# A change to a kernel

A Trainium2 kernel in Tile. Each change is traced through the code before it is run; then its result is given, and at the end why.

## The inputs

From the reference program:

~~~python
D_MODEL = 1024
BATCH = 1
SEQ = 256
DEPTH = 1
HEAD_DIM = 64
RWKV_HEADS = 8
RWKV_WIDTH = RWKV_HEADS * HEAD_DIM
MOBA_HEADS = 8
MOBA_WIDTH = MOBA_HEADS * HEAD_DIM
DECAY_LORA = 64
AAA_LORA = 64
GATE_LORA = 160
MOBA_BLOCK = 256
MOBA_TOPK = 3
Q_CHUNK = 64
ROT_DIM = HEAD_DIM // 4
ROPE_THETA = 500000.0
D_FF = 2816
CONV_WIDTH = 3
NORM_EPS = 1e-6
GN_EPS = 64e-5
N_BRANCH = 2
RWKV_IN = 3 * RWKV_WIDTH + DECAY_LORA + AAA_LORA + GATE_LORA
MOBA_IN = 3 * MOBA_WIDTH
GATE_IN = N_BRANCH * D_MODEL
IN_COLS = RWKV_IN + MOBA_IN + GATE_IN
kernel_name = 'hybrid_rwkv7_moba_convffn_block'
_drawn_inputs = setup_inputs
def setup_inputs(seed: int = 0) -> dict:
    key = jax.random.key(seed)
    ks = iter(jax.random.split(key, 32))
    L = DEPTH
    f32 = jnp.float32
    def nrm(shape, scale):
        return jax.random.normal(next(ks), shape, f32) * scale
    def unif(shape, lo, hi):
        return jax.random.uniform(next(ks), shape, f32, lo, hi)
    x = nrm((BATCH, SEQ, D_MODEL), 1.0)
    positions = jnp.broadcast_to(jnp.arange(SEQ, dtype=jnp.int32), (BATCH, SEQ))
    return {
        'x': x,
        'positions': positions,
        'norm1_g': 1.0 + nrm((L, D_MODEL), 0.02),
        'w_in': nrm((L, D_MODEL, IN_COLS), D_MODEL ** -0.5),
        'rwkv_mu': unif((L, RWKV_IN), 0.0, 1.0),
        'w_decay_up': nrm((L, DECAY_LORA, RWKV_WIDTH), 0.5 * DECAY_LORA ** -0.5),
        'decay_bias': unif((L, RWKV_WIDTH), -6.5, -1.5),
        'w_aaa_up': nrm((L, AAA_LORA, RWKV_WIDTH), 0.5 * AAA_LORA ** -0.5),
        'aaa_bias': nrm((L, RWKV_WIDTH), 0.1),
        'w_gate_up': nrm((L, GATE_LORA, RWKV_WIDTH), GATE_LORA ** -0.5),
        'rwkv_k_k': 0.85 + nrm((L, RWKV_WIDTH), 0.05),
        'rwkv_k_a': 1.0 + nrm((L, RWKV_WIDTH), 0.05),
        'rwkv_r_k': nrm((L, RWKV_HEADS, HEAD_DIM), 0.1),
        'rwkv_ln_g': 1.0 + nrm((L, RWKV_WIDTH), 0.02),
        'rwkv_ln_b': nrm((L, RWKV_WIDTH), 0.02),
        'q_norm_g': 1.0 + nrm((L, HEAD_DIM), 0.02),
        'k_norm_g': 1.0 + nrm((L, HEAD_DIM), 0.02),
        'w_branch_a': nrm((L, RWKV_WIDTH, D_MODEL), RWKV_WIDTH ** -0.5),
        'w_branch_b': nrm((L, MOBA_WIDTH, D_MODEL), MOBA_WIDTH ** -0.5),
        'w_out': nrm((L, D_MODEL, D_MODEL), D_MODEL ** -0.5),
        'norm2_g': 1.0 + nrm((L, D_MODEL), 0.02),
        'w_ffn_up': nrm((L, D_MODEL, 2 * D_FF), D_MODEL ** -0.5),
        'ffn_conv_w': nrm((L, CONV_WIDTH, D_FF), CONV_WIDTH ** -0.5),
        'ffn_conv_b': nrm((L, D_FF), 0.02),
        'w_ffn_down': nrm((L, D_FF, D_MODEL), D_FF ** -0.5),
    }
def setup_inputs(seed=0):
    import zlib
    import numpy as np
    out = dict(_drawn_inputs(seed))
    spreads = {}
    factors = {'norm1_g': 3.945,
     'w_decay_up': 8.0,
     'aaa_bias': 4.131,
     'rwkv_k_k': 30.566,
     'rwkv_k_a': 2.938,
     'rwkv_ln_g': 60.685,
     'rwkv_ln_b': 57.073,
     'q_norm_g': 29.251,
     'k_norm_g': 28.695,
     'norm2_g': 11.317,
     'ffn_conv_b': 16.134}
    for name, (base, spread) in spreads.items():
        noise = np.random.default_rng([zlib.crc32(name.encode()), seed]).standard_normal(out[name].shape)
        drawn = base * np.exp(spread * noise) if base else spread * noise
        out[name] = jnp.asarray(drawn.astype(out[name].dtype))
    for name, factor in factors.items():
        out[name] = (out[name] * factor).astype(out[name].dtype)
    return out
~~~

## The kernel

This version passes the check below. Parts that the changes do not touch are left out, as marked.

~~~python
import math
from contextlib import ExitStack
import numpy as np
import concourse.bass as bass
import concourse.tile as tile
from concourse import mybir
F32 = mybir.dt.float32
F32R = mybir.dt.float32r
I32 = mybir.dt.int32
AF = mybir.ActivationFunctionType
OP = mybir.AluOpType
AX = mybir.AxisListType
PSUM = bass.MemoryType.PSUM
DRAM = bass.MemoryType.DRAM
S = 256
D = 1024
H = 8
N = 64
CW = 512
DFF = 2816
RWKV_IN = 1824
MOBA0 = RWKV_IN
GATE0 = RWKV_IN + 3 * CW
ROT = 16
HALF = 8
NORM_EPS = 1e-6
GN_EPS = 64e-5
SLACK = {"chain": 1.7, "att": 1.4, "lv1": 2.5, "gn": 2.0}
DEC = math.exp(-0.5)
NEG = -3.0e38
def body(tc, x, positions, norm1_g, w_in, rwkv_mu, w_decay_up, decay_bias, w_aaa_up,
# ... lines 32 to 36 left out
    with ctx:
        cst = ctx.enter_context(tc.tile_pool(name="cst", bufs=1))
        wp = ctx.enter_context(tc.tile_pool(name="wp", bufs=1))
        sb = ctx.enter_context(tc.tile_pool(name="sb", bufs=1))
        ps = ctx.enter_context(tc.tile_pool(name="ps", bufs=1, space=PSUM))
        dr = ctx.enter_context(tc.tile_pool(name="dr", bufs=1, space=DRAM))
        joined = [False]
        NB4, NRAW, NHI, NLO = 10, 4, 4, 3
        def b8(name, shape):
            return sb.tile(shape, F32, name=name, tag="b8", bufs=5)
        def b4(name, shape=(128, 4, 256), dt=F32):
            return sb.tile(list(shape), dt, name=name, tag="b4", bufs=NB4)
        def by(name, shape=(128, 4, 256), dt=F32):
            return cst.tile(list(shape), dt, name=name, tag="by", bufs=4)
        def t1(name, shape=(128, 256), dt=F32):
            return sb.tile(list(shape), dt, name=name, tag="c1", bufs=8)
        def b2(name, shape, dt=F32):
            return sb.tile(shape, dt, name=name, tag="b2", bufs=9)
        def acc(name="acc"):
            return ps.tile([128, 512], F32, name=name, tag="acc", bufs=3)
        def chp(name="ch"):
            return ps.tile([128, 512], F32, name=name, tag="ch", bufs=3)
        def atp(name="at"):
            return ps.tile([128, 512], F32, name=name, tag="at", bufs=2)
        xr = x.rearrange("b s d -> (b s) d")
        def load_x(eng):
            xs = []
            for t in range(2):
                xt = b4("x").rearrange("p a b -> p (a b)")
                for cs in (slice(0, 512), slice(512, 1024)):
                    eng[t].dma_start(xt[:, cs], xr[t * 128:(t + 1) * 128, cs])
                xs.append(xt)
            return xs
        def rows(ap, n):
            return ap.rearrange("o d -> (o d)").rearrange("(n c) -> n c", c=128)
        p0 = t1("p0", (8, 128))
        p1 = t1("p1", (43, 128))
        p2 = t1("p2", (96, 128))
        mu1 = rwkv_mu[0]
        rk1 = r_k[0].rearrange("h n -> (h n)").rearrange("(n c) -> n c", c=128)
        x_sb = load_x((nc.sync, nc.sync))
        nc.scalar.dma_start(p0, rows(norm1_g, 8))
        first_low = []
        AR = b8("AR", [128, 16, 2, 64])
        ones = cst.tile([128, 512], mybir.dt.bfloat16, name="ones")
        jp = t1("jp", (128, 128), I32)
        jl = t1("jl", (128, 2, 64), I32)
        ident = cst.tile([128, 128], F32, name="ident")
        eps1 = cst.tile([128, 2], F32, name="eps1")
        warm = cst.tile([128, 1], F32, name="warm")
        gmask = cst.tile([128, 128], F32, name="gmask")
        bones = cst.tile([128, 128], F32, name="bones")
        rowf = cst.tile([128, 1], F32, name="rowf")
        cmask = cst.tile([128, 128], F32, name="cmask")
        rst = cst.tile([128, 4 * S], mybir.dt.bfloat16, name="rst")
        def late_consts():
            pool.memset(rst, 1.0)
            pool.memset(rst.rearrange("p (c i) -> p c i", i=64)[:, :, 0:1], 0.0)
            pool.memset(wgu[0:96, 1], 0.0)
            pool.memset(bones, 0.0)
            for q in range(2):
                pool.memset(bones[64 * q:64 * q + 64, 64 * q:64 * q + 64], 1.0)
            pool.tensor_scalar(gmask[:, 0:64], jl[:, 0], 0.0, None, op0=OP.is_gt)
            pool.tensor_scalar(gmask[:, 64:128], jl[:, 1], 0.0, None, op0=OP.is_ge)
            pool.tensor_scalar(cmask, jp, 0.0, NEG, op0=OP.is_gt, op1=OP.mult)
        def masks():
            dve.tensor_reduce(rowf, ident.rearrange("p (a b c) -> p a b c", a=4, b=2)[:, :, 1, :],
                              axis=AX.XY, op=OP.add)
        par = cst.tile([128, 51], F32, name="par")
        cpar = cst.tile([128, 96], F32, name="cpar")
        G1, MU, DB, AB, KK_, KA, RK, LG, LB = 0, 8, 23, 27, 31, 35, 39, 43, 47
        omm = cst.tile([128, 15], F32, name="omm")
        omka = cst.tile([128, 4], F32, name="omka")
        pts = []
        def params_turned():
            pe.transpose(pts[0][:, 0:43], p1, ident[:43, :43])
        def late_params():
            pt = pts[0]
            dve.tensor_copy(par[:, 8:51], pt[:, 0:43])
            dve.tensor_scalar(omm, par[:, MU:MU + 15], -1.0, 1.0, op0=OP.mult, op1=OP.add)
            dve.tensor_scalar(omka, par[:, KA:KA + 4], -1.0, 1.0, op0=OP.mult, op1=OP.add)
        def mlp_params():
            pt = atp("pt")
            pe.transpose(pt[:, 0:96], p2, ident[:96, :96])
            dve.tensor_copy(cpar, pt[:, 0:96])
        def col(i):
            return par[:, i:i + 1]
        wdu = cst.tile([128, CW], F32, name="wdu")
        wgu = cst.tile([128, 2, CW], F32, name="wgu")
        gqk = cst.tile([128, 2, 64], F32, name="gqk")
        posi = sb.tile([128, 2], I32, name="posi")
        loads, at_ = [], 0
        for r, n in ((mu1[0:1792].rearrange("(n c) -> n c", c=128), 14),
                     (mu1[1696:1824].rearrange("(n c) -> n c", c=128), 1),
                     (rows(decay_bias, 4), 4), (rows(aaa_bias, 4), 4), (rows(k_k, 4), 4), (rows(k_a, 4), 4),
                     (rk1, 4), (rows(ln_g, 4), 4), (rows(ln_b, 4), 4)):
            loads.append((p1[at_:at_ + n], r))
            at_ += n
        loads += [(wdu[0:64], w_decay_up[0]), (wdu[64:128], w_aaa_up[0]),
                  (wgu[:, 0], w_gate_up[0, 0:128]), (wgu[96:128, 1], w_gate_up[0, 128:160])]
        for i, g in enumerate((q_norm_g, k_norm_g)):
            loads.append((gqk[:, i], bass.AP(tensor=g.tensor, offset=g.offset, ap=[[0, 128], [1, 64]])))
        loads.append((posi, positions[0].rearrange("(t p) -> p t", p=128)))
        loads += [(p2[0:66], conv_w[0].rearrange("w (n c) -> (w n) c", c=128)), (p2[66:88], rows(conv_b, 22)),
                  (p2[88:96], rows(norm2_g, 8))]
        def small_loads(n):
            for _ in range(n):
                nc.gpsimd.dma_start(*loads.pop(0))
        last_exp, last_tanh = [], []
        trig = cst.tile([128, 2, 2, HALF], F32, name="trig")
        def rope_tables():
            ang = sb.tile([128, 2, 2, HALF], F32, name="ang")
            posf = sb.tile([128, 2], F32, name="posf")
            dve.tensor_copy(posf, posi)
            inv = sb.tile([128, HALF], F32, name="inv")
# ... lines 152 to 156 left out
            turns = sb.tile([128, 2, 2, HALF], F32, name="turns")
            MAGIC = 12582912.0
# ... lines 159 to 168 left out
            dve.tensor_scalar(ang[:, 1], ang[:, 1], math.pi / 2, None, op0=OP.add)
            dve.tensor_scalar(ang, ang, 3.1415925, -3.1415925, op0=OP.min, op1=OP.max)
            with tc.issue_after(last_exp[-1]):
                act.activation(trig, ang, AF.Sin)
        queue, raws, halves, ready = [], [], [], []
        skipped = [0]
        def load_next(first=False, early=False):
            if skipped[0]:
                skipped[0] -= 1
            elif queue:
                ap = queue.pop(0)
                k, c = ap.shape[1], ap.shape[2]
                raw = b4("raw", (128, 1024)) if early else wp.tile([128, 1024], F32, name="raw", tag="raw", bufs=NRAW)
                rv = raw[:, :k * c].rearrange("p (k c) -> p k c", k=k)
                for ks in ((slice(0, 2), slice(2, 4)) if first else (slice(0, k),)):
                    nc.sync.dma_start(rv[:, ks], ap[:, ks])
                raws.append((raw, k, c))
        nhi = [0]
        def split_hi():
            if raws:
                nhi[0] += 1
                eng = act
                raw, k, c = raws.pop(0)
                hi = wp.tile([128, 1024], F32R, name="whi", tag="whi", bufs=NHI)
                if eng is act:
                    act.copy(hi[:, :k * c], raw[:, :k * c])
                else:
                    eng.tensor_copy(hi[:, :k * c], raw[:, :k * c])
                halves.append((raw, hi, k, c))
        def split_lo(eng=dve):
            if halves:
                raw, hi, k, c = halves.pop(0)
                n = k * c
                lo = wp.tile([128, 1024], F32R, name="wlo", tag="wlo", bufs=NLO)
                eng.tensor_tensor(lo[:, :n], raw[:, :n], hi[:, :n].bitcast(F32), op=OP.subtract)
                ready.append((hi[:, :n].rearrange("p (k c) -> p k c", k=k),
                              lo[:, :n].rearrange("p (k c) -> p k c", k=k)))
                load_next()
        def weights(n=1):
            w = ready.pop(0)
            for _ in range(n):
                split_lo()
                split_hi()
            return w
        win = w_in[0].rearrange("(k p) c -> p k c", p=128)
        def run(gen):
            for _ in gen:
                pass
        def wst(o, n, xh, xl):
            nk, k0 = xh.shape[1], 0
            while k0 < nk:
                wh, wl = weights()
                kb = wh.shape[1]
                for m in range(n):
                    om, ms = o[:, m * 256:m * 256 + 256], slice(m * 128, m * 128 + 128)
                    for k in range(kb):
                        pe.matmul(om, wh[:, k, ms], xh[:, k0 + k], start=k0 + k + m == 0, stop=False,
                                  skip_group_check=True)
                        pe.matmul(om, wh[:, k, ms], xl[:, k0 + k], start=False, stop=False,
                                  skip_group_check=True)
                    for k in range(kb):
                        pe.matmul(om, wl[:, k, ms], xh[:, k0 + k], start=False,
                                  stop=k0 + k == nk - 1 and m == n - 1, skip_group_check=True)
                    yield 0.33 * kb, 0
                k0 += kb
        def xst(ps_, xh, xl, ahead=False):
            nk, k0 = xh.shape[1], 0
            kb = 1024 // ps_[0].shape[1]
            while k0 < nk:
                wh, wl = weights({nk - 2 * kb: 2, nk - kb: 0}.get(k0, 1) if ahead else 1)
                kb = wh.shape[1]
                for t in range(2):
                    ts = slice(t * 128, t * 128 + 128)
                    for k in range(kb):
                        K = k0 + k
                        pe.matmul(ps_[t], xh[:, K, ts], wh[:, k], start=K == 0, stop=False)
                        pe.matmul(ps_[t], xl[:, K, ts], wh[:, k], start=False, stop=False)
                    for k in range(kb):
                        K = k0 + k
# ... lines 248 to 254 left out
        def kh(ap, c0, n):
            kb = 1024 // n
            return [ap[:, k:k + kb, c0:c0 + n] for k in range(0, ap.shape[1], kb)]
# ... lines 258 to 267 left out
        WCUT = (0, 512, 1024)
# ... lines 269 to 275 left out
        hx = cst.tile([128, 8, 2, S], F32R, name="hx", tag="hx")
        hh, hl = hx[:, :, 0], hx[:, :, 1]
        def shift(dst, p, i):
            act.activation(dst, p, AF.Copy, scale=omm[:, i:i + 1])
            dve.scalar_tensor_tensor(dst[:, 1:S], p[:, 0:S - 1], col(MU + i), dst[:, 1:S],
                                     op0=OP.mult, op1=OP.add)
        def first_steps():
# ... lines 283 to 294 left out
            def keep_warm(n):
                for _ in range(n):
                    pe.matmul(p, ones[:, 0:128], ones, start=True, stop=True)
            keep_warm(8)
            pool.iota(jp, pattern=[[1, 128]], base=0, channel_multiplier=-1)
# ... lines 300 to 303 left out
            nc.gpsimd.dma_start(*loads.pop(4))
            act.activation(warm, eps1[:, 0:1], AF.Sqrt)
            ss = sb.tile([128, 2, 2], F32, name="ss1")
            rs = sb.tile([128, 2], F32, name="rs1")
            bk = [b("xt") for b in (chp, chp, chp, atp, atp, acc, acc)]
            def at(k):
                return bk[min(k, 6)][:, 0 if k < 7 else 256:256 if k < 7 else 512]
            for t in range(2):
                xn = [b2("xn1", [128, 512]) for _ in range(2)]
                for hf in range(2):
                    act.activation(xn[hf], x_sb[t][:, hf * 512:hf * 512 + 512], AF.Square,
                                   accum_out=ss[:, t, hf:hf + 1])
                    if hf == 0:
                        dve.tensor_scalar(ss[:, t, 0:1], ss[:, t, 0:1], 1.0 / D, NORM_EPS,
                                          op0=OP.mult, op1=OP.add)
                act.activation(rs[:, t:t + 1], ss[:, t, 1:2], AF.Sqrt, scale=1.0 / D, bias=ss[:, t, 0:1])
                dve.reciprocal(rs[:, t:t + 1], rs[:, t:t + 1])
                for hf in range(2):
                    src = x_sb[t][:, hf * 512:hf * 512 + 512]
                    if t and hf:
                        act.activation(xn[hf], src, AF.Copy, scale=rs[:, t:t + 1])
                    else:
                        for cs in ((slice(0, 256), slice(256, 512)) if t else (slice(0, 512),)):
                            dve.tensor_scalar(xn[hf][:, cs], src[:, cs], rs[:, t:t + 1], None, op0=OP.mult)
                if t == 0:
# ... lines 329 to 337 left out
            def high(k):
                if k in (1, 3):
                    dve.tensor_scalar(hh[:, k], at(k), col(G1 + k), None, op0=OP.mult)
                else:
                    act.activation(hh[:, k], at(k), AF.Copy, scale=col(G1 + k))
            def low(k):
                first_low.append(dve.scalar_tensor_tensor(hl[:, k], at(k), col(G1 + k), hh[:, k].bitcast(F32),
                                                          op0=OP.mult, op1=OP.subtract).ins)
            w = []
            for b in range(2):
                raw, k, c = raws.pop(0)
                hi = wp.tile([128, 1024], F32R, name="whi", tag="whi", bufs=NHI)
                lo = wp.tile([128, 1024], F32R, name="wlo", tag="wlo", bufs=NLO)
                w.append((raw, hi, lo))
            raw, hi, lo = w[0]
            for cs in (slice(0, 512), slice(512, 1024)):
                pool.tensor_copy(hi[:, cs], raw[:, cs])
            for k in range(8):
                high(k)
            for cs in (slice(0, 512), slice(512, 1024)):
                pool.tensor_tensor(lo[:, cs], raw[:, cs], hi[:, cs].bitcast(F32), op=OP.subtract)
            act.copy(w[1][1], w[1][0])
# ... lines 360 to 362 left out
            def first(b, lo_, xx, ks=(0, 1, 2, 3)):
                wv = w[b][lo_ + 1].rearrange("p (k c) -> p k c", k=4)
                for k in ks:
                    for m in range(2):
                        pe.matmul(p[:, m * 256:m * 256 + 256], wv[:, k, m * 128:m * 128 + 128], xx[:, 4 * b + k],
                                  start=lo_ + b + k + m == 0 and xx is hh, stop=lo_ + b + k + m == 6,
                                  skip_group_check=True)
            pts.append(atp("pt"))
            first(0, 0, hh)
            first(0, 1, hh, (0, 1))
# ... lines 373 to 383 left out
            late_consts()
            xwa = t1("xwa")
            xg = b2("xg", [128, 2, S])
            shift(xwa, p[:, 0:256], 12)
# ... lines 388 to 392 left out
        E = mybir.EngineType
        with tc.manual_schedule(engines={E.PE, E.Activation, E.DVE, E.Pool}):
            xwa, xg = first_steps()
        def proj2():
            p = acc()
            yield from wst(p, 2, hh, hl)
            return p
        def now(gen):
            while True:
                try:
                    next(gen)
                except StopIteration as e:
                    return e.value
        p = acc()
        run(wst(p, 1, hh, hl))
        shift(xg[:, 1], p[:, 0:256], 14)
        def flat(t):
            return t.rearrange("p a b -> p (a b)")
        def ch16(t):
            return t.rearrange("p a (c i) -> p (a c) i", i=64)
        def ch4(t):
            return t.rearrange("p a (c i) -> p a c i", i=64)
        def bsl(q):
            return slice(64 * (1 - q), 64 * (1 - q) + 64)
        def half(q):
            return slice(64 * q, 64 * q + 64)
        zs = {}
        done = {}
        yah = []
        PAR = ((0, half(0)), (1, half(1)))
        QA = ((0, 0), (1, 1), (0, 1), (1, 0))
        def gslot(ct, c=0):
            return 8 * (ct % 2) + 4 * (ct // 2) + c
        def proj4(nm, i0):
            z = b4("z" + nm)
            for j in range(2):
                p = yield from proj2()
                for i in range(2):
                    shift(z[:, 2 * j + i], p[:, i * 256:(i + 1) * 256], i0 + 2 * j + i)
            zs[nm] = z
        def need(nm, d):
            while nm not in d:
                yield 0, 0.5
        def chain():
            sg, av, kp = b4("sg"), b4("av"), b4("kp")
            pw = [[(chp if j else atp)() for _ in range(2)] for j in range(2)]
            for ct in range(4):
                for n, lo_ in enumerate((0, 64)):
                    pe.matmul(pw[ct // 2][n][:, ct % 2 * 256:ct % 2 * 256 + 256],
                              wdu[lo_:lo_ + 64, ct * 128:(ct + 1) * 128],
                              xwa[lo_:lo_ + 64], start=True, stop=True)
            for ct in range(4):
                for n, (dst, bi) in enumerate(((sg, DB), (av, AB))):
                    act.activation(dst[:, ct], pw[ct // 2][n][:, ct % 2 * 256:ct % 2 * 256 + 256], AF.Sigmoid,
                                   bias=col(bi + ct))
            yield 2.2, 3.0
            act.activation(xg[:, 0], xg[:, 0], AF.Sigmoid)
            act.activation(xg[:, 1], xg[:, 1], AF.Sigmoid)
            L = by("L")
            dve.tensor_tensor_scan(flat(L), rst, flat(sg), 0.0, op0=OP.mult, op1=OP.add)
            e2, e3 = sg, L
            act.activation(flat(e2), flat(L), AF.Exp, scale=-DEC)
            last_exp.append(act.activation(flat(e3), flat(L), AF.Exp, scale=DEC).ins)
            for ct in range(4):
                act.activation(kp[:, ct], av[:, ct], AF.Identity, scale=col(KA + ct),
                               bias=omka[:, ct:ct + 1])
            PC = cst.tile([128, 4, 4], F32, name="PC")
            dve.tensor_copy(PC, ch4(e2)[:, :, :, 63])
            yield 0.1, 6.0
            yield from need("k", zs)
            zk = zs["k"]
            sq = by("sq")
            for ct in range(4):
                act.activation(sq[:, ct], zk[:, ct], AF.Square, scale=col(KK_ + ct))
            yield 0, 4.5
            kk = sq
            for j in range(2):
                p = chp("pss")
                for a in range(2):
                    pe.matmul(p[:, a * 256:a * 256 + 256], bones, sq[:, 2 * j + a], start=True, stop=True)
                kj = flat(kk[:, 2 * j:2 * j + 2])
                dve.tensor_scalar(kj, p, 1e-24, None, op0=OP.max)
                last_exp.append(act.activation(kj, kj, AF.Sqrt).ins)
                dve.reciprocal(kj, kj)
            yield 0.9, 3.0
            dve.tensor_tensor(flat(kp), flat(kp), flat(zk), op=OP.mult)
            for ct in range(4):
                dve.scalar_tensor_tensor(kk[:, ct], zk[:, ct], col(KK_ + ct), kk[:, ct],
                                         op0=OP.mult, op1=OP.mult)
            KB = cst.tile([128, 2112], F32, name="KB", tag="KB")
            def kbv(q, a):
                return KB[:, 64 * q:64 * q + 2048].rearrange("p (u a i) -> p u a i", a=2, i=64)[:, :, a]
            def kb(q, u):
                return KB[half(q), 128 * u + 64 * q:128 * u + 64 * q + 128]
            dve.scalar_tensor_tensor(AR[:, :, 0, 1:64], ch16(kk)[:, :, 1:64], -1.0,
                                     ch16(e2)[:, :, 0:63], op0=OP.mult, op1=OP.mult)
            act.activation(AR[:, :, 0, 0], ch16(kk)[:, :, 0], AF.Copy, scale=-1.0)
            yield 0, 2.0
            bb = av
            dve.tensor_tensor(flat(bb), flat(kk), flat(av), op=OP.mult)
            yield 0, 1.0
            pool.tensor_tensor(kbv(0, 1), ch16(bb), ch16(e3), op=OP.mult)
            for q, hs in PAR:
                dve.tensor_tensor(kbv(q, q)[hs], ch16(kp)[hs], ch16(e3)[hs], op=OP.mult)
                yield 0, 1.0
            yield from need("r", zs)
            zr = zs["r"]
            dve.tensor_tensor(AR[:, :, 1], ch16(zr), ch16(e2), op=OP.mult)
            yield 0, 1.0
            G = [b8(f"G{q}", [128, 16, 128]) for q in range(2)]
            d1 = dr.tile([128, 256], F32, name="d1")
            d2 = dr.tile([128, 256], F32, name="d2")
            d3 = dr.tile([8, 2, 8, 256], F32, name="d3")
            Tb = sb.tile([128, 16, 16], F32, name="Tb")
            def banks(nm):
                return [[(chp if j else atp)(nm) for _ in range(2)] for j in range(2)]
            yield 0, 4.0
            KBt = [b2("KBt", [128, 4, 128]) for _ in range(3)]
            pk = [[p.rearrange("p (c a i) -> p c a i", c=2, a=4) for p in pj] for pj in banks("pk")]
            for c in range(3):
                for ct in range(4):
                    for q, hs in PAR:
                        pe.transpose(pk[c // 2][q][:, c % 2, ct], kb(q, 4 * ct + c), ident[hs, hs])
            for c in range(3):
                for q, hs in PAR:
                    act.copy(KBt[c][:, :, hs], pk[c // 2][q][:, c % 2])
            yield 1.4, 4.0
            with tc.issue_after(first_low[-1]):
                masks()
            for g in range(2):
                pg = [[p.rearrange("p (u i) -> p u i", u=4) for p in pj] for pj in banks("pgr")]
                for ct in (2 * g, 2 * g + 1):
                    for c in range(4):
                        u = 4 * ct + c
                        for q, hs in PAR:
                            pe.matmul(pg[ct % 2][q][:, c], kb(q, u), AR[hs, u].rearrange("p a i -> p (a i)"),
                                      start=True, stop=True)
                for ct in (2 * g, 2 * g + 1):
                    for q in range(2):
                        dve.tensor_tensor(G[q][:, gslot(ct):gslot(ct) + 4], pg[ct % 2][q],
                                          gmask[:, None, :].to_broadcast([128, 4, 128]), op=OP.mult)
                yield 2.1, (5.0, 0.1)[g]
            both = (nc.gpsimd, nc.sync)
            hp = ExitStack()
            hp.enter_context(tc.high_priority())
            for q, hs in PAR:
                for b in range(4):
                    q0 = bsl(q).start + 16 * b
                    r0 = (q * 4 + b) * 16
                    both[b % 2].dma_start(d1[r0:r0 + 16].rearrange("u (j i) -> j u i", j=16),
                                          G[q][q0:q0 + 16, :, 16 * b:16 * b + 16])
                nc.gpsimd.dma_start(Tb[hs], d1[hs].rearrange("u (j i) -> u j i", j=16))
            Xb = b2("Xb", [128, 2, 16, 16])
            dve.memset(Xb[:, 0], 0.0)
            dve.memset(Xb[:, 0].rearrange("p i n -> p (i n)")[:, 0:256:17], 1.0)
            tmp = b2("tmp", [128, 512])
            mid_ = sb.tile([128, 64], F32, name="mid")
            def sub(t, r, c, n, w):
                f = t.rearrange("p i n -> p (i n)")
                o = 16 * r + c
                return bass.AP(tensor=f.tensor, offset=f.offset + o * f.ap[-1][0],
                               ap=[f.ap[0], [68, n], [1, w]])
            def diag(t, r, c, nr, nc_):
                f = t.rearrange("p i n -> p (i n)")
                return bass.AP(tensor=f.tensor, offset=f.offset + 16 * r + c,
                               ap=[f.ap[0], [68, 4], [16, nr], [1, nc_]])
            def spread(v, ax, n):
                d = list(v.shape)
                return (v[:, :, :, None] if ax == 3 else v[:, :, None, :]).to_broadcast(
                    d[:2] + ([d[2], n] if ax == 3 else [n, d[2]]))
            X_ = Xb[:, 0]
            dve.tensor_copy(diag(X_, 1, 0, 3, 1)[:, :, :, 0], sub(Tb, 0, 1, 4, 3))
            for j in (1, 2):
                ni, nn = 3 - j, j + 1
# ... lines 567 to 571 left out
            for w, at_ in ((4, (0, 8)), (8, (0,))):
# ... lines 573 to 575 left out
                for a_, o in enumerate(at_):
                    dve.tensor_tensor(tv[:, a_],
                                      Tb[:, o:o + w, o + w:o + 2 * w].rearrange("p k i -> p i k")[:, :, None, :]
                                      .to_broadcast([128, w, w, w]),
                                      X_[:, o:o + w, o:o + w].rearrange("p k n -> p n k")[:, None, :, :]
                                      .to_broadcast([128, w, w, w]), op=OP.mult)
                dve.tensor_reduce(mv.rearrange("p a i n -> p (a i n)"),
                                  tv.rearrange("p a i n k -> p (a i n) k"), axis=AX.X, op=OP.add)
                for a_, o in enumerate(at_):
                    dve.tensor_tensor(tv[:, a_],
                                      X_[:, o + w:o + 2 * w, o + w:o + 2 * w][:, :, None, :]
                                      .to_broadcast([128, w, w, w]),
                                      mv[:, a_].rearrange("p k n -> p n k")[:, None, :, :]
                                      .to_broadcast([128, w, w, w]), op=OP.mult)
                for a_, o in enumerate(at_):
                    dve.tensor_reduce(X_[:, o + w:o + 2 * w, o:o + w], tv[:, a_], axis=AX.X, op=OP.add)
# ... lines 592 to 597 left out
            X = b4("X", (128, 16, 64))
# ... lines 599 to 615 left out
            VU = b8("VU", [128, 4, 2, 4, 64])
            for j in range(2):
                pv = chp("pv").rearrange("p (a q n) -> p a q n", a=4, q=2)
                for ct in range(4):
                    pe.transpose(pv[:, ct].rearrange("p q n -> p (q n)"), zv[:, ct, j * 128:j * 128 + 128], ident)
# ... lines 621 to 624 left out
            Z0 = b4("Z0", (128, 2, 4, 2, 64))
            pz = [chp("pz0").rearrange("p (c j n) -> p c j n", c=4, j=2) for _ in range(2)]
            for c in range(4):
                for j in range(2):
                    for q, a in QA:
                        ct = 2 * j + a
                        pe.matmul(pz[q][bsl(a), c, j], G[q][half(q), gslot(ct, c), 0:64],
                                  VU[half(q), c, q, ct], start=True, stop=True)
            for q in range(2):
                act.copy(Z0[:, q], pz[q])
            yield 1.4, 3.0
            bp = zr
            for ct in range(4):
                dve.scalar_tensor_tensor(bp[:, ct], zr[:, ct], col(RK + ct), kp[:, ct],
                                         op0=OP.mult, op1=OP.mult)
            bon = zr
            A1 = b4("A1")
            for j in range(2):
                p, pg = (chp(), chp("pg")) if j else (atp(), atp("pg"))
                for i in range(2):
                    ct = 2 * j + i
                    cs, os = slice(ct * 128, ct * 128 + 128), slice(i * 256, i * 256 + 256)
                    pe.matmul(p[:, os], bones, bp[:, ct], start=True, stop=True)
                    pe.matmul(pg[:, os], wgu[:, 0, cs], xg[:, 0], start=True, stop=False)
                    pe.matmul(pg[:, os], wgu[:, 1, cs], xg[:, 1], start=False, stop=True)
                yield 2.7, 0.2
                dve.tensor_tensor(bon[:, 2 * j:2 * j + 2].rearrange("p a b -> p (a b)"), p,
                                  zv[:, 2 * j:2 * j + 2].rearrange("p a b -> p (a b)"), op=OP.mult)
                for i in range(2):
                    ct = 2 * j + i
                    pgi = pg[:, i * 256:i * 256 + 256]
                    act.activation(A1[:, ct], pgi, AF.Copy, scale=col(LG + ct))
                    dve.scalar_tensor_tensor(bon[:, ct], bon[:, ct], col(LB + ct), pgi,
                                             op0=OP.add, op1=OP.mult)
            A2 = bon
            def quad(side, h):
                return slice(64 * side + 32 * h, 64 * side + 32 * h + 32)
            def two_banks(nm, n):
                return [chp(nm)[:, 0:8 * n].rearrange("p (u n) -> p u n", n=n) for _ in range(2)]
            yield 0, 4.5
            pp = two_banks("pp", 32)
            for h in range(2):
                for i in range(8):
                    for q, a in QA:
                        u = 8 * a + i
                        pe.matmul(pp[q][quad(1 - a, h), i], G[q][quad(1 - q, h), u, 32 * h:32 * h + 32],
                                  X0[quad(1 - q, h), u], start=True, stop=True)
                if h == 0:
                    yield 0.6, 2.5
            P = b2("P", [128, 2, 8, 32])
            with tc.high_priority():
                act.copy(P[:, 0], pp[0])
                dve.tensor_copy(P[:, 1], pp[1])
            yield 0.6, 2.5
            px = two_banks("px", 16)
            for i in range(8):
                for q, a in QA:
                    s_ = quad(1 - a, 0)
                    pe.matmul(px[a][quad(1 - q, 0), i], X[s_, 8 * q + i, 0:32], P[s_, q, i, 0:16],
                              start=True, stop=True)
            for a in range(2):
                for q in range(2):
                    v = X0[quad(1 - q, 0), 8 * a:8 * a + 8, 0:16]
                    with tc.high_priority():
                        dve.scalar_tensor_tensor(v, px[a][quad(1 - q, 0)], rowf[quad(1 - q, 0)], v,
                                                 op0=OP.mult, op1=OP.add)
            yield 0.6, 2.5
            pt = chp("pxt")[:, 0:256].rearrange("p (u n) -> p u n", n=16)
            for h in range(2):
                for u in range(16):
                    for a in range(2):
                        s_ = quad(1 - a, h)
                        pe.matmul(pt[s_.start:s_.start + 16, u], P[s_, u // 8, u % 8, 0:16],
                                  X[s_, u, 32 * h + 16:32 * h + 32], start=True, stop=True)
                if h == 0:
                    yield 0.6, 2.5
            for h in range(2):
                for a in range(2):
                    r0 = quad(a, h).start
                    with tc.high_priority():
                        act.copy(X[r0:r0 + 16, :, 32 * h + 16:32 * h + 32], pt[r0:r0 + 16])
            yield 0.6, 2.5
            pp = two_banks("pp", 32)
            for i in range(8):
                for q, a in QA:
                    u = 8 * a + i
                    pe.matmul(pp[q][quad(1 - a, 1), i], G[q][quad(1 - q, 0), u, 32:64],
                              X0[quad(1 - q, 0), u], start=True, stop=True)
            P = b2("P", [128, 2, 8, 32])
            with tc.high_priority():
                for q in range(2):
                    act.copy(P[quad(0, 1), q], pp[q][quad(0, 1)])
                    dve.tensor_copy(P[quad(1, 1), q], pp[q][quad(1, 1)])
            yield 0.6, 3.0
            pt = chp("pxt").rearrange("p (u n) -> p u n", n=32)
            for u in range(16):
                for a in range(2):
                    pe.matmul(pt[quad(1 - a, 0), u], P[quad(1 - a, 1), u // 8, u % 8],
                              X[quad(1 - a, 1), u, 32:64], start=True, stop=True)
            with tc.high_priority():
                act.copy(X[quad(0, 0), :, 32:64], pt[quad(0, 0)])
                dve.tensor_copy(X[quad(1, 0), :, 32:64], pt[quad(1, 0)])
# ... lines 727 to 730 left out
            def group_norm():
                for c in range(4):
                    yield from need(c, ny)
                    y = ny[c]
                    cs = slice(64 * c, 64 * c + 64)
                    st = sb.tile([128, 3, 4], F32, name="st", tag="st", bufs=2)
                    dve.tensor_reduce(st[:, 0], y, axis=AX.X, op=OP.add)
                    dve.tensor_scalar(st[:, 0], st[:, 0], -1.0 / N, None, op0=OP.mult)
                    yc, sq2 = t1("yc", (128, 4, 64)), t1("sq2", (128, 4, 64))
                    dve.tensor_tensor(yc, y, st[:, 0][:, :, None].to_broadcast([128, 4, 64]), op=OP.add)
                    act.activation(sq2, yc, AF.Square)
                    yield 0, 0.8
                    dve.tensor_reduce(st[:, 1], sq2, axis=AX.X, op=OP.add)
                    dve.tensor_scalar(st[:, 1], st[:, 1], 1.0 / N, GN_EPS, op0=OP.mult, op1=OP.add)
                    pool.tensor_tensor(st[:, 2], st[:, 1], eps1[:, 1:2].to_broadcast([128, 4]), op=OP.pow)
                    dve.tensor_tensor(yc, yc, st[:, 2][:, :, None].to_broadcast([128, 4, 64]), op=OP.mult)
                    yield 0, 3.0 if c < 3 else 4.0
                    while not joined[0] and "chain" not in done:
                        yield 0, 0.1
                    p = chp("pc").rearrange("p (a n) -> p a n", a=8)
                    for j in range(2):
                        pe.transpose(p[:, 2 * j:2 * j + 2].rearrange("p a n -> p (a n)"),
                                     yc[:, 2 * j:2 * j + 2].rearrange("p q n -> p (q n)"), ident)
                    yf = t1("yf", (128, 4, 64))
                    dve.tensor_tensor(yf, p[:, 0:4], A1[:, :, cs], op=OP.mult)
                    dve.tensor_tensor(yf, yf, A2[:, :, cs], op=OP.add)
# ... lines 757 to 759 left out
            threads.insert(1, ["gn", group_norm(), 0.0])
            joined[0] = True
            St = None
            for c in range(4):
                def two(nm):
                    return [chp(nm).rearrange("p (a n) -> p a n", a=8) for _ in range(2)]
                if St is not None:
                    pz = two("pz")
                    for j in range(2):
                        for q, a in QA:
                            ct = 2 * j + a
                            pe.matmul(pz[q][bsl(a), j], AR[half(q), 4 * ct + c, 0], St[half(q), ct],
                                      start=True, stop=True)
                    with tc.high_priority():
                        for q in range(2):
                            dve.tensor_tensor(Z0[:, q, c], pz[q][:, 0:2], Z0[:, q, c], op=OP.add)
                    yield 0.5, 2.3
                pu = two("pu")
                for j in range(2):
                    for q, a in QA:
                        pe.matmul(pu[a][bsl(q), j], X[bsl(a), 8 * q + 4 * j + c], Z0[bsl(a), q, c, j],
                                  start=True, stop=True)
                with tc.high_priority():
                    for a in range(2):
                        act.copy(VU[bsl(0), c, 0, a:4:2], pu[a][bsl(0), 0:2])
                        dve.tensor_copy(VU[bsl(1), c, 1, a:4:2], pu[a][bsl(1), 0:2])
                yield 0.6, 2.3
                if c < 3:
                    pS = chp("pS").rearrange("p (a n) -> p a n", a=8)
                    for h in range(8):
                        ct, q = divmod(h, 2)
                        pe.matmul(pS[half(q), ct], KBt[c][:, ct, half(q)], VU[:, c, q, ct],
                                  start=True, stop=True)
                    Sn = t1("Sn", (128, 4, 64))
                    pcb = PC[:, :, c][:, :, None].to_broadcast([128, 4, 64])
                    with tc.high_priority():
                        if St is None:
                            dve.tensor_tensor(Sn, pS[:, 0:4], pcb, op=OP.mult)
# ... lines 798 to 801 left out
                if St is not None:
                    for j in range(2):
                        for q, a in QA:
                            ct = 2 * j + a
                            pe.matmul(py[q][half(a), j], AR[half(q), 4 * ct + c, 1], St[half(q), ct],
                                      start=j == 0, stop=False, skip_group_check=True)
                for j in range(2):
                    for q, a in QA:
# ... lines 810 to 820 left out
        def finish_qk(p, i, t):
# ... lines 822 to 827 left out
            r2 = sb.tile([128, 8], F32, name="r2", tag="r2", bufs=2)
# ... lines 829 to 834 left out
            ro = sb.tile([128, 4, 8, HALF], F32, name="ro", tag="ro", bufs=2)
# ... lines 836 to 844 left out
        def flat3(t):
            return t.rearrange("p h n -> p (h n)")
        def attention():
# ... lines 848 to 862 left out
            sc1 = cst.tile([128, 2112], F32, name="sc1", tag="KB")[:, 0:2048].rearrange("p (h k) -> p h k", k=256)
# ... lines 864 to 877 left out
            def softmax(t, j, nh, sc):
                nk = 128 * (t + 1)
                mx = sb.tile([128, nh], F32, name="mx", tag="mx", bufs=2)
                dve.tensor_reduce(mx, sc, axis=AX.X, op=OP.max)
                dve.tensor_scalar(mx, mx, -0.125, None, op0=OP.mult)
                sm = sb.tile([128, nh], F32, name="sm", tag="sm", bufs=2)
                for h in range(nh):
                    act.activation(sc[:, h], sc[:, h], AF.Exp, scale=0.125, bias=mx[:, h:h + 1],
                                   accum_out=sm[:, h:h + 1])
                dve.reciprocal(sm, sm)
                dve.tensor_tensor(sc, sc, sm[:, :, None].to_broadcast([128, nh, nk]), op=OP.mult)
            def turned_w(t, j, nh, sc):
                pTs = []
                for g in range(2):
                    pp = atp("ppt")
                    pT = b2("pT", [128, 512])
                    for i in range(4):
                        h, b = g * nh // 2 + i // (t + 1), i % (t + 1)
                        pe.transpose(pp[:, i * 128:i * 128 + 128], sc[:, h, b * 128:b * 128 + 128], ident)
                    act.copy(pT, pp)
                    pTs.append(pT)
                return pTs
            def weighted(t, pTs):
                po = atp("po").rearrange("p (i c) -> p i c", i=4)
                for ct in range(4):
                    for b in range(t + 1):
                        for q, hs in PAR:
                            n = (2 * ct + q) * (t + 1) + b
                            pe.matmul(po[hs, ct], qkv[2][:, b, 2 * ct + q],
                                      pTs[n // 4][:, n % 4 * 128:n % 4 * 128 + 128],
                                      start=ct + b == 0, stop=ct == 3 and b == t, skip_group_check=True)
                hv = ybh[:, :, t * 128:t * 128 + 128]
                act.copy(hv, po)
                dve.tensor_tensor(ybl[:, :, t * 128:t * 128 + 128], po, hv.bitcast(F32), op=OP.subtract)
# ... lines 912 to 929 left out
        def gates(br, j):
            if j % 2 == 0:
                gt2 = b4("gt", (128, 2, 512))
                gts[br][j:j + 2] = gt2[:, 0], gt2[:, 1]
            p = yield from proj2()
            last_tanh[:] = [act.activation(gts[br][j], p, AF.Tanh, scale=0.5).ins]
# ... lines 936 to 954 left out
            def attention_input(i):
                qkv.append(b4("qkv", (128, 2, 8, 64)))
                ps_ = [acc(), acc()]
                yield from xst(ps_, hh, hl)
                for t in range(2):
                    finish_qk(ps_[t], i, t)
# ... lines 961 to 997 left out
        mhl += [sb.tile([128, 8, S], F32R, name=n, tag="b8", bufs=5) for n in ("mh", "ml")]
        run(branch(0, *yah))
        mh, ml = mhl
        hx = cst.tile([128, 8, 2, S], F32R, name="hx", tag="hx")
        hh, hl = hx[:, :, 0], hx[:, :, 1]
        ss = sb.tile([128, 2, 2], F32, name="ss2")
        rs = sb.tile([128, 2], F32, name="rs2")
        rsb = t1("rsb")
        def turned(k0, k1):
            for k in range(k0, k1, 2):
                p = (chp if k < 6 else atp)("xt").rearrange("p (k t c) -> p k t c", k=2, t=2)
                for t in range(2):
                    for i in range(2):
                        pe.transpose(p[:, i, t], x_sb[t][:, (k + i) * 128:(k + i) * 128 + 128], ident)
                for i in range(2):
                    pk = p[:, i].rearrange("p t c -> p (t c)")
                    a = act.activation(hh[:, k + i], pk, AF.Copy, scale=cpar[:, 88 + k + i:89 + k + i]).ins
                    d = dve.scalar_tensor_tensor(hl[:, k + i], pk, cpar[:, 88 + k + i:89 + k + i], hh[:, k + i].bitcast(F32),
                                                 op0=OP.mult, op1=OP.subtract).ins
            return a, d
# ... lines 1018 to 1028 left out
        def token_scale():
            rx = t1("rx2", (128, 2, 128))
            p = atp("prs")
            for t in range(2):
                dve.tensor_reduce(rs[:, t:t + 1], ss[:, t], axis=AX.X, op=OP.add)
            dve.tensor_scalar(rs, rs, 1.0 / D, NORM_EPS, op0=OP.mult, op1=OP.add)
            pool.tensor_tensor(rs, rs, eps1[:, 1:2].to_broadcast([128, 2]), op=OP.pow)
            dve.tensor_copy(rx, rs[:, :, None].to_broadcast([128, 2, 128]))
            for t in range(2):
                pe.transpose(p[:, t * 128:t * 128 + 128], rx[:, t], ident)
            act.copy(rsb, p[:, 0:S])
# ... lines 1040 to 1052 left out
        def summed(dst, p):
            dve.tensor_reduce(dst, p.rearrange("p (a s) -> p s a", a=2), axis=AX.X, op=OP.add)
# ... lines 1055 to 1114 left out
        of = out.rearrange("b s d -> (b s) d")
# ... lines 1116 to 1136 left out
_INS = ['x', 'positions', 'norm1_g', 'w_in', 'rwkv_mu', 'w_decay_up', 'decay_bias', 'w_aaa_up',
# ... lines 1138 to 1140 left out
def kernel(**inputs):
# ... lines 1142 to 1145 left out
    for name in _INS:
        a = np.ascontiguousarray(inputs[name])
        arrays[f"in_{name}_dram"] = a
        args.append(nc.dram_tensor(f"in_{name}_dram", a.shape, mybir.dt.from_np(a.dtype),
                                   kind="ExternalInput").ap())
    args.append(nc.dram_tensor("out_0_dram", (1, S, D), F32, kind="ExternalOutput").ap())
# ... lines 1152 to 1156 left out
~~~

## The check

Each version is built for the chip and then run in the instruction-level simulator with its race detector on. The run must end, and the outputs must be finite and agree with the reference within bounds. A version can fail by a data race, a semaphore race, a deadlock, NaN or inf, wrong values, a read of memory that it has not written, or a refusal by the build. The simulator fills memory that was never written with NaN and refuses most reads of bytes that still belong to an earlier tile. Tile gives a tile its slot at its first write; tiles of one tag take their slots in the order in which the code first writes them, while other ready work may be reordered; a deadlock over slots is found when the kernel is built.

## Change 1, to the kernel above

~~~diff
--- before.py
+++ after.py
@@ -88,6 +88,7 @@
         bones = cst.tile([128, 128], F32, name="bones")
         rowf = cst.tile([128, 1], F32, name="rowf")
         cmask = cst.tile([128, 128], F32, name="cmask")
+        spread16 = cst.tile([128, 128], F32, name="spread16")
         rst = cst.tile([128, 4 * S], mybir.dt.bfloat16, name="rst")
         def late_consts():
             pool.memset(rst, 1.0)
@@ -102,6 +103,8 @@
         def masks():
             dve.tensor_reduce(rowf, ident.rearrange("p (a b c) -> p a b c", a=4, b=2)[:, :, 1, :],
                               axis=AX.XY, op=OP.add)
+            dve.tensor_scalar(spread16[:, 0:64], rowf.to_broadcast([128, 64]), -0.0625, 0.0625, op0=OP.mult, op1=OP.add)
+            dve.tensor_scalar(spread16[:, 64:128], rowf.to_broadcast([128, 64]), 0.0625, None, op0=OP.mult)
         par = cst.tile([128, 51], F32, name="par")
         cpar = cst.tile([128, 96], F32, name="cpar")
         G1, MU, DB, AB, KK_, KA, RK, LG, LB = 0, 8, 23, 27, 31, 35, 39, 43, 47
@@ -458,6 +461,8 @@
                                bias=omka[:, ct:ct + 1])
             PC = cst.tile([128, 4, 4], F32, name="PC")
             dve.tensor_copy(PC, ch4(e2)[:, :, :, 63])
+            with tc.issue_after(last_exp[-1]):
+                masks()
             yield 0.1, 6.0
             yield from need("k", zs)
             zk = zs["k"]
@@ -465,20 +470,25 @@
             for ct in range(4):
                 act.activation(sq[:, ct], zk[:, ct], AF.Square, scale=col(KK_ + ct))
             yield 0, 4.5
+            p = chp("pss")
+            for ct in range(4):
+                pe.matmul(p[32 * ct:32 * ct + 32, 0:256], bones[:, 0:128:4], sq[:, ct], start=True, stop=True,
+                          skip_group_check=True)
+            rq = t1("rq")
+            dve.tensor_scalar(rq, p[:, 0:256], 1e-24, None, op0=OP.max)
+            last_exp.append(act.activation(rq, rq, AF.Sqrt).ins)
+            dve.reciprocal(rq, rq)
+            yield 0.5, 5.0
+            dve.tensor_tensor(flat(kp), flat(kp), flat(zk), op=OP.mult)
             kk = sq
-            for j in range(2):
-                p = chp("pss")
-                for a in range(2):
-                    pe.matmul(p[:, a * 256:a * 256 + 256], bones, sq[:, 2 * j + a], start=True, stop=True)
-                kj = flat(kk[:, 2 * j:2 * j + 2])
-                dve.tensor_scalar(kj, p, 1e-24, None, op0=OP.max)
-                last_exp.append(act.activation(kj, kj, AF.Sqrt).ins)
-                dve.reciprocal(kj, kj)
-            yield 0.9, 3.0
-            dve.tensor_tensor(flat(kp), flat(kp), flat(zk), op=OP.mult)
+            pr = [(chp, atp)[ct % 2]("prx")[:, 0:256] for ct in range(4)]
             for ct in range(4):
-                dve.scalar_tensor_tensor(kk[:, ct], zk[:, ct], col(KK_ + ct), kk[:, ct],
+                g = slice(32 * ct, 32 * ct + 32)
+                pe.matmul(pr[ct], spread16[g], rq[g], start=True, stop=True)
+            for ct in range(4):
+                dve.scalar_tensor_tensor(kk[:, ct], zk[:, ct], col(KK_ + ct), pr[ct],
                                          op0=OP.mult, op1=OP.mult)
+            yield 0.5, 0
             KB = cst.tile([128, 2112], F32, name="KB", tag="KB")
             def kbv(q, a):
                 return KB[:, 64 * q:64 * q + 2048].rearrange("p (u a i) -> p u a i", a=2, i=64)[:, :, a]
@@ -517,8 +527,6 @@
                 for q, hs in PAR:
                     act.copy(KBt[c][:, :, hs], pk[c // 2][q][:, c % 2])
             yield 1.4, 4.0
-            with tc.issue_after(first_low[-1]):
-                masks()
             for g in range(2):
                 pg = [[p.rearrange("p (u i) -> p u i", u=4) for p in pj] for pj in banks("pgr")]
                 for ct in (2 * g, 2 * g + 1):
~~~

### Trace

1. The diff, hunk by hunk.
 - Hunk 1: a new tile `spread16`, [128,128] F32 in `cst`, 512 B per partition.
 - Hunk 2: `masks()` gains two DVE `tensor_scalar` writes, `spread16[:, 0:64]` and `spread16[:, 64:128]`, reading `rowf`.
 - Hunk 3: `masks()` is called in `chain` after `PC`, under `tc.issue_after(last_exp[-1])`.
 - Hunk 4: the two `pss` banks become one. Four M=32 matmuls write it, a new `rq` (tag `c1`, 8 slots) holds the root and reciprocal, four `prx` tiles (tags `ch` and `at`) take K=32 matmuls, and the final product reads PSUM. Yields change.
 - Hunk 5: the old call of `masks()` is removed.

2. `rowf` values. `ident.rearrange("p (a b c) -> p a b c", a=4, b=2)[:, :, 1, :]` picks columns 32a+16..32a+31. Row p has its single 1 at column p, so `rowf[p]` is 1 when p%32 >= 16 and 0 otherwise. The first new line gives 0.0625 − 0.0625·rowf: 1/16 for p%32 < 16, else 0. The second gives 1/16 for p%32 >= 16, else 0. Both halves of all 128 columns are written. The operands are SBUF with fp32 immediates. `rowf.to_broadcast([128, 64])` has the form `eps1[:, 1:2].to_broadcast([128, 4])` on a [128,1] view; the tiles are used as access patterns throughout (`ident.rearrange`, `f.tensor`). Legal.

3. Is `rowf` ready for its readers, and is `ident`? `ident` is filled in the left-out part of `first_steps`, but `params_turned` and `mlp_params` read the same name, and Tile tracks the write. The three DVE instructions form read-after-write pairs on `rowf` that Tile orders with semaphores. The later reader, the `px` update with `rowf[quad(1 - q, 0)]`, comes further down than the new call, so the removed call leaves no reader ahead of its writer. `gmask`, used by the `pg` products, comes from `late_consts`, not from `masks`.

4. Does `issue_after(last_exp[-1])` do harm? `last_exp[-1]` is at that point the `Exp` into `e3`, an Activation instruction traced a few lines above. The helper adds edges only from instructions traced on that instruction's engine; the block traces DVE only. So it probably adds no edge, and `masks()` may issue earlier than intended. That can only cost or save time, since the data edges from `ident` stay. If an edge were added, it would point backward to an instruction that does not depend on `masks`, so no cycle arises.

5. First matmul set. For ct=0: `p[0:32, 0:256]` = `bones[:, 0:128:4]`ᵀ @ `sq[:, 0]`, with K=128, M=32, N=256. Column m of the stationary is column 4m of `bones`: m=0..15 gives columns 0..60, the first 64-row head; m=16..31 gives 64..124, the second. So row 32ct+m holds head 0's sum for m<16 and head 1's for m>=16. ct=1 writes 32..63, ct=2 64..95, ct=3 96..127. All 128 rows of columns 0..255 are written before `rq` reads `p[:, 0:256]`, so no unwritten byte is met.

6. Legality and accumulation bits. Output starts 0, 32, 64 and 96 with M=32 are column tiles. The Trainium skill's PSUM page says that `first_mm` clears the bank for the quadrants written, so four starts in one bank in four different quadrants do not disturb each other, and each is a whole group with start and stop. All four use the full K, so they are not different row tiles; different column tiles may share the bank on disjoint partitions. The step-4 stationary pattern steps within the partition and dim 0 is untouched, so the partition rule holds. 256 columns fit the bank.

7. `rq`: max with 1e-24, Sqrt on Activation, reciprocal on DVE, on [128,256] F32. Every row is a positive sum, clamped, so no inf. Tile orders DVE, ACT and DVE again across `rq`.

8. Second matmul set. `spread16[g]` is [32,128] and `rq[g]` is [32,256], both from partition 32ct, so K=32 with row starts 0, 32, 64, 96. Result row m<64 is the sum over the 16 rows with p%32<16 of rq/16, thus head 0's inverse norm; m>=64 gives head 1's. The sixteen summands are copies of one value and 1/16 is a power of two, so the value matches the old `bones` result up to fp32 rounding. `zk`'s 128 partitions of ct are heads 2ct and 2ct+1 in halves of 64: the same layout.

9. Can four different row tiles collide in one bank? That is the warned case: row tiles of TensorE in one tiling mode may not write one bank quadrant together. `pr` is `[chp, atp, chp, atp]`, four separate [128,512] F32 tiles of 2 KiB, one bank each. All four are written before the DVE loop reads any in code order, so ct=0 and ct=2 hold two of three `ch` slots, and ct=1 and ct=3 hold both `at` slots. Live tiles never share a bank. DVE reading `pr[0]` while PE writes `pr[3]` is a different bank. Reuse of the `pss` slot waits for the DVE read of `p`.

10. Do the slots deadlock? No new PSUM tile lives across a yield: `p` is drained by `rq`'s first write before `yield 0.5, 5.0`, and `pr` is drained before `yield 0.5, 0`. Demand is at most three `ch` and two `at`; `banks("pk")` further on takes two and two. The `at` tiles of attention have printed readers (`act.copy(pT, pp)`, `act.copy(hv, po)`) that read nothing of `prx`. `rq` crosses one yield in `c1`, with eight slots; `xwa` ended with the `pw` matmuls, `p0`, `p1`, `jp` and `jl` in the opening. The group norm's `yc`, `sq2`, `yf` and the `Sn` tiles start much later. The new yield costs may shift other threads' interleaving; parts of `attention` and `branch` are left out, so that order cannot be formed, but no printed line closes a cycle.

11. The product: `scalar_tensor_tensor(kk[:, ct], zk[:, ct], col(KK_ + ct), pr[ct], ...)` has one PSUM tensor input, one SBUF tensor and an SBUF pointer scalar, all starting at partition 0. The limit of one PSUM input is kept, and output is F32 in SBUF. `kk` is `sq`, overwritten after the matmuls read it; Tile tracks that write-after-read, and `rq` lies on the path anyway. Later readers (`AR`, `bb`) see `kk` as before.

12. Names. `p`, `g` and `rq` are locals of `chain`; `g` is rebound by `for g in range(2)`, and `group_norm` binds its own `p`. `kp *= zk` moves after one yield but still precedes `kbv` and `bp`. `last_exp` still ends with a Sqrt for `rope_tables`. Growth of 512 B in `cst` is small.

13. Forecast. No fault followed from the steps. The riskiest access is the four row-tile matmuls of `prx`, closed by `pr = [(chp, atp)[ct % 2]("prx")[:, 0:256] for ct in range(4)]`, which gives each its own bank. The residual doubt is the shifted interleaving with left-out threads and the cross-engine `issue_after`. A pass is expected.

Verdict before the run: it passes the check (chance of passing: 84 in 100).

### Result

The version passed the check. It also gave the right result on a Trainium2 chip.

## Why change 1 passed

A near version failed with a data race:

~~~text
PsumBankConflict: PSUM bank conflict (core 0): PE WRITE(prx_699) and the earlier PE WRITE(prx_699) both use PSUM bank 3, partitions 0-31, and nothing orders them: the earlier instruction is PE instruction #331 and engine PE is only synchronized with PE instructions through #300. PSUM collision: two Tensor Engine matmuls from different row tiles (stationary operands at SBUF partitions 0 and 32, tiling mode 32x128) write the same PSUM bank quadrant (partitions 0-127 and 0-127) without ordering. The PE array runs different row tiles of one tiling mode concurrently; on trn2 this is NRT error 1004 (PSUM_COLLISION) at 4 or more fp32 columns per matmul and silently wrong sums at 1-2 columns.
[cut]
~~~

From that version to this one:

~~~diff
--- before.py
+++ after.py
@@ -482,10 +482,10 @@
             dve.tensor_tensor(flat(kp), flat(kp), flat(zk), op=OP.mult)
             kk = sq
-            pr = [chp("prx").rearrange("p (a c) -> p a c", a=2) for _ in range(2)]
+            pr = [(chp, atp)[ct % 2]("prx")[:, 0:256] for ct in range(4)]
             for ct in range(4):
                 g = slice(32 * ct, 32 * ct + 32)
-                pe.matmul(pr[ct // 2][:, ct % 2], spread16[g], rq[g], start=True, stop=True)
+                pe.matmul(pr[ct], spread16[g], rq[g], start=True, stop=True)
             for ct in range(4):
-                dve.scalar_tensor_tensor(kk[:, ct], zk[:, ct], col(KK_ + ct), pr[ct // 2][:, ct % 2],
+                dve.scalar_tensor_tensor(kk[:, ct], zk[:, ct], col(KK_ + ct), pr[ct],
                                          op0=OP.mult, op1=OP.mult)
             yield 0.5, 0
~~~

The easiest place to break is the spread product. `g = slice(32 * ct, 32 * ct + 32)` starts the stationary operand `spread16[g]` at partitions 0, 32, 64 and 96, so the four matmuls are four row tiles, each writing all 128 partitions of its output.

In the near version, `pr = [chp("prx").rearrange("p (a c) -> p a c", a=2) for _ in range(2)]` put two of them in one bank: ct 0 and 1 in the first tile, 2 and 3 in the second. Its message names two `prx_699` writes in bank 3, with stationary operands at partitions 0 and 32. That is ct 0 and 1, in disjoint columns of one tile.

The deciding rule, in the message and on the Trainium skill's PSUM page, is that different row tiles of one tiling mode may not write the same bank quadrant at the same time. Queue order on TensorE does not separate them.

Here `pr = [(chp, atp)[ct % 2]("prx")[:, 0:256] for ct in range(4)]` gives each row tile its own tile: two from the three `ch` slots and two from the two `at` slots. Each `ps.tile([128, 512], F32, ...)` fills one 2 KiB bank.

The `pss` matmuls share one bank safely. Each contracts over all 128 partitions, and they write disjoint quadrants, `p[32 * ct:32 * ct + 32, 0:256]`.

The trace in hindsight. The forecast was right. Step 9 decided it: it raised the row-tile collision that the near version met and closed it with the four-tile `pr` line. Step 12 is false in "`kp *= zk` moves after one yield": that product already stood after one yield, `yield 0.9, 3.0`, and now stands after `yield 0.5, 5.0`. Step 10 left the interleaving open because parts of `attention` and `branch` are left out; the result settles that this build has no slot deadlock. Step 4's doubt over `issue_after` caused no failure, though the run does not show whether an edge was added.

To carry over. When a change splits a contraction into matmuls whose stationary operands start at partitions 0, 32, 64 and 96, check that no two row tiles of one tiling mode write the same PSUM bank quadrant without ordering, since disjoint columns of one bank do not keep them apart.
